# A change to a kernel

A Trainium2 kernel in raw Bass. Each change is traced through the code before it is run; then its result is given, and at the end why.

## The inputs

From the reference program:

~~~python
D_MODEL = 1024
BATCH = 1
SEQ = 256
DEPTH = 2
MIX_WIDTH = D_MODEL
HEAD_DIM = 64
ATTN_WIDTH = D_MODEL // 2
N_Q_HEADS = ATTN_WIDTH // HEAD_DIM
N_KV_HEADS = N_Q_HEADS // 4
KV_WIDTH = N_KV_HEADS * HEAD_DIM
WINDOW = 128
BLOCK = 128
ROPE_THETA = 500000.0
ROPE_DIM = HEAD_DIM // 4
CONV_WIDTH = D_MODEL // 4
CONV_K = 3
POOL_WIDTH = D_MODEL // 4
POOL_WINDOWS = (2, 4, 8, 16)
POOL_GROUP = POOL_WIDTH // len(POOL_WINDOWS)
IN_WIDTH = ATTN_WIDTH + 2 * KV_WIDTH + 3 * CONV_WIDTH + POOL_WIDTH
IN_SPLITS = (ATTN_WIDTH,
             ATTN_WIDTH + KV_WIDTH,
             ATTN_WIDTH + 2 * KV_WIDTH,
             ATTN_WIDTH + 2 * KV_WIDTH + CONV_WIDTH,
             ATTN_WIDTH + 2 * KV_WIDTH + 2 * CONV_WIDTH,
             ATTN_WIDTH + 2 * KV_WIDTH + 3 * CONV_WIDTH)
PEER_HEADS = 8
PEER_NKEYS = 128
PEER_EXPERTS = PEER_NKEYS * PEER_NKEYS
PEER_QDIM = 256
PEER_TOPK = 16
PEER_CHUNK = 128
EPS = 1e-6
MASK_VALUE = -1e30
RMS_EPS = 1e-6
Q_BLOCK = 128
def setup_inputs(seed=0):
    out = dict(first_inputs(seed))
    for name, value in second_inputs(seed + 1).items():
        if name != "x":
            out[name + "_2"] = value
    return out
def setup_inputs(seed=0):
    import zlib
    import numpy as np
    out = dict(_drawn_inputs(seed))
    spreads = {}
    factors = {'norm1_g': 3.192,
     'norm2_g': 20.043,
     'q_norm_g': 8.0,
     'k_norm_g': 8.0,
     'attn_sink': 8.0,
     'mla_q_norm_2': 5.907,
     'mla_kv_norm_2': 2.963,
     'pool_scale': 2.942,
     'rel_bias_2': 3.349,
     'norm_mix_post_2': 6.021,
     'norm_mlp_pre_2': 5.667,
     'norm_mlp_post_2': 6.268,
     'diff_lambda_2': 6.849,
     'diff_subln_2': 8.0}
    for name, (base, spread) in spreads.items():
        noise = np.random.default_rng([zlib.crc32(name.encode()), seed]).standard_normal(out[name].shape)
        drawn = base * np.exp(spread * noise) if base else spread * noise
        out[name] = __import__('jax').numpy.asarray(drawn.astype(out[name].dtype))
    for name, factor in factors.items():
        out[name] = (out[name] * factor).astype(out[name].dtype)
    return out
~~~

## The kernel

This version passes the check below. Parts that the changes do not touch are left out, as marked.

~~~python
from contextlib import ExitStack
import numpy as np
import concourse.bass as bass
from concourse import mybir
F32 = mybir.dt.float32
F32R = mybir.dt.float32r
I32 = mybir.dt.int32
U32 = mybir.dt.uint32
ALU = mybir.AluOpType
ACT = mybir.ActivationFunctionType
X = mybir.AxisListType.X
P = 128
D = 1024
S = 256
T = S // P
KD = D // P
DEPTH = 2
# ... lines 18 to 23 left out
NKEYS = 128
PLACES = 2
HALVES = ((0, 0), (0, 1), (1, 0))
# ... lines 27 to 29 left out
DH, MH, LH = 4, 4, 8
NOPE, ROPE2, VD = 64, 32, 64
LQ = NOPE + ROPE2
# ... lines 33 to 35 left out
BW = 512
# ... lines 37 to 41 left out
ARENA = 39424
N_CONSTS = 7
ROUND_MAGIC = 1.5 * 2 ** 23
class Ring:
    def __init__(self, full, free, uses, per_full=1):
        self.full, self.free, self.per_full = full, free, per_full
        self.at, self.per, self.base = {}, {}, {}
# ... lines 49 to 55 left out
    def buf(self, block, name):
        return self.at[block, name][0]
    def count(self, block, l, name):
        return self.base[block] + l * self.per[block] + self.at[block, name][1] + 1
    def free_at(self, block, l, name):
        return self.free[self.buf(block, name)], self.count(block, l, name)
    def full_at(self, block, l, name, more=0):
        return self.full[self.buf(block, name)], (self.count(block, l, name) + more) * self.per_full
    def emptied_at(self, block, l, name):
        return self.free[self.buf(block, name)], self.count(block, l, name) + 1
    def full_sem(self, block, name):
        return self.full[self.buf(block, name)]
    def free_sem(self, block, name):
        return self.free[self.buf(block, name)]
class Signal:
    def __init__(self, sem, a=0, b=0, step=1, primed=0):
        self.sem, self.step, self.primed = sem, step, primed
        self.per = {"a": a, "b": b}
        self.base = {"a": 0, "b": DEPTH * a}
    def at(self, block, l, k):
        return self.sem, (self.base[block] + l * self.per[block] + k) * self.step + self.primed
    def two_before(self, block, l, k):
        return self.sem, self.base[block] + l * self.per[block] + k
class Region:
    def __init__(self, tensor, start=0):
        self.t, self.at = tensor, start
    def take(self, *shape):
        n = int(np.prod(shape))
        v = self.t[:, self.at:self.at + n]
        self.at += n
        if len(shape) == 2:
            v = v.rearrange("p (a b) -> p a b", a=shape[0])
        elif len(shape) == 3:
            v = v.rearrange("p (a b c) -> p a b c", a=shape[0], b=shape[1])
        elif len(shape) == 4:
            v = v.rearrange("p (a b c d) -> p a b c d", a=shape[0], b=shape[1], c=shape[2])
        return v
def spread(ap, axis, n):
    v = ap.unsqueeze(axis)
    shape = list(v.shape)
    shape[axis] = n
    return v.broadcast_to(shape)
# ... lines 98 to 104 stand in the diff
ACCS = {
    "a": [f"ada{i}" for i in range(12)] + [f"in{i}" for i in range(4)] + ["pool0", "pool1"]
         + [f"sc{i}" for i in range(4)] + ["out0", "out1", "wq0", "s0", "wq1", "s1", "wq2", "s2", "wq3", "s3"],
# ... lines 108 to 112 left out
TURNS = {
    "a": [f"h1_{i}" for i in range(4)] + ["keys", "q0", "q1", "k"] + [f"pv{g}" for g in range(4)]
         + ["mix0", "mix1"] + [f"h2_{i}" for i in range(4)] + ["pairs0", "pairs1"],
    "b": [f"h_{i}" for i in range(4)] + [f"pv{g}" for g in range(4)] + ["cq", "ckv", "pv4", "pv5"]
         + [f"qm{i}" for i in range(4)] + [f"km{i}" for i in range(4)] + [f"pv{g}" for g in range(6, 10)]
# ... lines 118 to 127 stand in the diff
    for _name in SLABS[_block]:
# ... lines 129 to 132 left out
    "b": [f"pt{g}_{i}" for g in range(10) for i in range(2)],
# ... lines 134 to 140 stand in the diff
    with ctx:
        def sem(name):
            return ctx.enter_context(nc.semaphore(name))
        def sb(name, shape, dt=F32):
            return ctx.enter_context(nc.sbuf_tensor(name, shape, dt))
        acc = ctx.enter_context(nc.psum_tensor("acc", [P, 2, 4, S], F32))
        prob_ps = ctx.enter_context(nc.psum_tensor("prob_ps", [P, 2, 512], F32))
        turn_ps = ctx.enter_context(nc.psum_tensor("turn_ps", [P, 2, 512], F32))
        y_ps = acc[:].rearrange("p b (n x) s -> p b n (x s)", n=2)
        slabs = Ring([sem("slab_full0"), sem("slab_full1")], [None, None], SLABS, per_full=32)
        accs = Ring([sem("acc_full0"), sem("acc_full1")], [sem("acc_free0"), sem("acc_free1")], ACCS)
        turns = Ring([sem("turn_full0"), sem("turn_full1")], [sem("turn_free0"), sem("turn_free1")], TURNS)
# ... lines 153 to 158 left out
        v_hi = Signal(sem("v_hi"), a=NKEYS)
        v_lo = Signal(sem("v_lo"), a=NKEYS)
        c_exp = sem("c_exp")
# ... lines 162 to 168 stand in the diff
        rstd_ready = Signal(sem("rstd_ready"), a=3, b=6)
# ... lines 170 to 180 left out
        gated_rows = Signal(sem("gated_rows"), a=S // TOKG)
# ... lines 182 to 188 stand in the diff
        gelu_done = Signal(sem("gelu_done"), a=NKEYS)
        wt_ready = Signal(sem("wt_ready"), a=NKEYS)
        v_used = Signal(sem("v_used"), a=NKEYS)
        u_in = [Signal(sem(f"u_in{q}"), a=NKEYS // PLACES, step=16) for q in range(PLACES)]
        v_in = [Signal(sem(f"v_in{q}"), a=NKEYS // PLACES, step=16) for q in range(PLACES)]
# ... lines 194 to 211 left out
        passed = {e: sem(f"passed_{e}") for e in ("sp", "pe", "dve", "pool")}
        x = sb("x", [P, T, D])
        ident = sb("ident", [P, P])
        iota = sb("iota", [P, P])
        small = sb("small", [P, 1024])
        with ExitStack() as first:
            arena, slab, hT = (first.enter_context(nc.sbuf_tensor(n, shape, F32)) for n, shape in
                               (("arena", [P, ARENA]), ("slab", [P, 2, 4096]), ("hT", [P, KD, S])))
        with ExitStack() as second:
            def half(name, shape, dt=F32R):
                return second.enter_context(nc.sbuf_tensor(name, shape, dt))
# ... lines 223 to 228 left out
        expert_u = slab[:, 0, 0:2 * D].rearrange("p (q d) -> p q d", q=PLACES)
# ... lines 230 to 304 left out
        rd = Region(arena)
        bn = rd.take(T, D)
        wpre, wpost, wmpre, wmpost = rd.take(D), rd.take(D), rd.take(D), rd.take(D)
# ... lines 308 to 312 left out
        qk_at = rd.at
# ... lines 314 to 316 left out
        dv, mv = rd.take(T, 512), rd.take(T, 512)
        cc = rd.take(T, 416)
        g_at = rd.at
        gates = rd.take(T, NB * D)
# ... lines 321 to 328 stand in the diff
        pTb = rd.take(2, 4, 2, P)
        relu_b = Region(arena, rd.at - 2048).take(2, 4, S)
# ... lines 331 to 333 left out
        cqT, ckvT = rd.take(2, S), rd.take(S)
        assert rd.at <= ARENA, rd.at
        with ExitStack() as third:
            def place(name, *shape, dt=F32R):
                return third.enter_context(nc.sbuf_tensor(name, [P, *shape], dt))
# ... lines 339 to 343 left out
            place("beside_relu", hi_at - uT_at - 2 * (FF // P) * S, dt=F32)
            w_hi2 = place("w_hi2", 2048)
# ... lines 346 to 351 stand in the diff
        flip = Region(arena, g_at).take(P)
        onehot = Region(arena, g_at + 128).take(512)
# ... lines 354 to 358 left out
        def acc_nat(b, n=512):
            return acc[:, b].rearrange("p (t x) s -> p t (x s)", t=2)[:, :, 0:n]
# ... lines 361 to 388 left out
        def slab_at(name, block):
            return slab[:, slabs.buf(block, name), :]
# ... lines 391 to 402 left out
            sp.sem_inc(passed["sp"], 1)
        def load_halves(sp, block, name, halves):
            for dst, src in halves:
                sp.dma_start(dst, src).then_inc(slabs.full_sem(block, name), 16)
        def packed(block, l, name, n=4096, k=None, width=512):
            src = io[f"pack_{block}"][l][:, PACK_AT[block][name]:PACK_AT[block][name] + n]
            dst = slab_at(name, block)
            if k is None:
                return [(dst[:, a:a + n // 2], src[:, a:a + n // 2]) for a in (0, n // 2)]
            dst = dst.rearrange("p (k n) -> p k n", n=512)[:, 0:k, 0:width]
            src = src.rearrange("p (k n) -> p k n", k=k)
            return [(dst[:, a:a + k // 2], src[:, a:a + k // 2]) for a in (0, k // 2)]
        def slabs_a(sp, l):
            for i, name in enumerate(SLABS["a"]):
                wait_slab_free(sp, "a", l, i)
                if name == "in3":
                    halves = packed("a", l, name, n=2048, k=KD, width=256)
# ... lines 420 to 426 stand in the diff
            for q in range(PLACES):
# ... lines 428 to 434 stand in the diff
                sp.wait_ge(*v_lo.at("a", l, i - 1))
                sp.sem_inc(passed["sp"], 1)
# ... lines 437 to 452 left out
        def mlp_high(u):
# ... lines 454 to 459 stand in the diff
                    sp.wait_ge(*mlp_half.at("b", l, MLP.index(name) - 1))
                    sp.sem_inc(passed["sp"], 1)
                else:
# ... lines 463 to 472 stand in the diff
                    s = MLP.index(name)
                    dst, src = slab_at(name, "b"), mlp_source(name, l)
                    sp.dma_start(dst[:, 0:2048], src(0)).then_inc(slabs.full_sem("b", name), 16)
                    if s >= 2:
                        wait_slab_free(sp, "b", l, i)
                    sp.dma_start(dst[:, 2048:4096], src(1)).then_inc(slabs.full_sem("b", name), 16)
# ... lines 479 to 482 left out
        def _(sp):
            sp.dma_start(x[:], io["x"][0].rearrange("(t p) d -> p t d", p=P)).then_inc(x_in, 16)
# ... lines 485 to 487 left out
                sp.sem_inc(passed["sp"], 1)
# ... lines 489 to 492 left out
                sp.sem_inc(passed["sp"], 1)
# ... lines 494 to 497 left out
        def _(pe):
# ... lines 499 to 507 left out
            def gemm_nat(block, l, use, name=None, a=0, n=512, lhs=None):
                name = name or use
                w = w8(block, name)
                pe.wait_ge(*slabs.full_at(block, l, name))
                pe.wait_ge(*accs.free_at(block, l, use))
                dst = acc_nat(accs.buf(block, use))
                matmul_nat(dst, hT if lhs is None else lhs, lambda k: w(k, a, n), n)\
                    .then_inc(accs.full_sem(block, use), 1)
# ... lines 516 to 519 left out
            def gemm_T(block, l, use):
                w = w8(block, use)
                pe.wait_ge(*slabs.full_at(block, l, use))
                pe.wait_ge(*accs.free_at(block, l, use))
# ... lines 524 to 529 stand in the diff
                for i, src in enumerate(blocks):
                    ins = pe.transpose(turn_ps[0:rows, b, i * P:i * P + P], src, ident[:])
                ins.then_inc(turns.full_sem(block, use), 1)
# ... lines 533 to 536 left out
            def wait_turned(block, l, *uses):
                for u in uses:
                    pe.wait_ge(*turns.emptied_at(block, l, u))
            def score(block, l, g):
                d = group(block, g)
                use = f"sc{g}"
                pe.wait_ge(*accs.free_at(block, l, use))
# ... lines 544 to 579 left out
            with pe.Fori(0, DEPTH) as l:
# ... lines 581 to 684 left out
                        ins.then_inc(gates_full.sem, 1)
# ... lines 686 to 701 stand in the diff
                    if not (isinstance(i, int) and i < 2):
# ... lines 703 to 707 left out
                    ins.then_inc(am_full.sem, 1)
                def combine(i, m, first=False, last=False):
# ... lines 710 to 718 left out
                        ins.then_inc(y_full.sem, 1)
# ... lines 720 to 739 stand in the diff
                combine(NKEYS - 2, 2)
                combine(NKEYS - 1, 3, last=True)
# ... lines 742 to 754 left out
            with pe.Fori(0, DEPTH) as l:
# ... lines 756 to 789 stand in the diff
                turn("b", l, "ckv", [bt[:, t, 0:P] for t in range(T)])
# ... lines 791 to 821 stand in the diff
                         rows=LQ)
                pe.wait_ge(*qk_ready.at("b", l, 4))
                for i in range(4):
                    turn("b", l, f"km{i}", [kf[:, t, (2 * i + c) * LQ:(2 * i + c + 1) * LQ] for c in range(2) for t in range(T)],
# ... lines 826 to 840 stand in the diff
# ... lines 841 to 847 left out
                for c in range(NB):
                    wait_turned("b", l, f"bt{2 * c}", f"bt{2 * c + 1}")
                    pe.wait_ge(*slabs.full_at("b", l, f"br{c}"))
                    w = slab_at(f"br{c}", "b").rearrange("p (k n) -> p k n", k=4)
                    for n in range(GC):
                        use = f"br{c}_{n}"
                        pe.wait_ge(*accs.free_at("b", l, use))
# ... lines 855 to 902 left out
        def keep_turned(eng, block, l, use, dst, rows=P, n=512):
            eng.wait_ge(*turns.full_at(block, l, use))
            src = turn_ps[0:rows, turns.buf(block, use), 0:n]
            if len(dst.shape) == 3:
                src = src.rearrange("p (k s) -> p k s", k=dst.shape[1])
            copy(eng, dst, src).then_inc(turns.free_sem(block, use), 1)
        def copy(eng, dst, src):
            return eng.copy(dst, src) if eng is nc.scalar else eng.tensor_copy(dst, src)
# ... lines 911 to 916 left out
        def _(act):
            act = nc.scalar
            def load(sem, dst, src):
                act.dma_start(dst, src).then_inc(sem, 16)
            def wide(row, n):
                return row.unsqueeze(0).broadcast_to([P, n])
# ... lines 923 to 955 left out
            with act.Fori(0, DEPTH) as l:
# ... lines 957 to 1008 left out
                act.copy(hTr[:, 0], hT[:]).then_inc(htr_hi.sem, 1)
# ... lines 1010 to 1013 left out
                act.wait_ge(*turns.emptied_at("a", l, "pairs1"))
                with act.Fori(0, S // TOKG // STEP) as it:
                    for j in range(STEP):
                        n = it * STEP + j
# ... lines 1018 to 1026 stand in the diff
                        act.wait_ge(*wt_ready.at("a", l, i - 1))
                    act.activation(ga[:, m % 2, :], prob_ps[:, m % 2, 0:S], ACT.Gelu).then_inc(gelu_done.sem, 1)
                def v_high(i, m, place):
                    act.wait_ge(*v_in[m % 2].at("a", l, place + 1))
# ... lines 1031 to 1046 stand in the diff
                v_high(NKEYS - 1, 3, (NKEYS - 1) // 2)
# ... lines 1048 to 1059 left out
            act.wait_ge(t5_done, 8)
# ... lines 1061 to 1076 stand in the diff
                    use = f"g{i}"
# ... lines 1078 to 1124 stand in the diff
                for c in range(NB):
                    keep_turned(act, "b", l, f"bt{2 * c}", brT[:, 4 * c:4 * c + 2])
# ... lines 1127 to 1130 left out
                def slab_high(i):
                    act.wait_ge(*slabs.full_at("b", l, MLP[i]))
                    for u in (2 * i, 2 * i + 1):
                        if u >= 3:
                            before = MLP[(u - 3) // 2]
# ... lines 1136 to 1187 left out
        def _(dve_):
# ... lines 1189 to 1305 left out
            with dve.Fori(0, DEPTH) as l:
# ... lines 1307 to 1458 left out
                    dve.drain()
# ... lines 1460 to 1467 stand in the diff
                    g = ga[:, m % 2, :]
# ... lines 1469 to 1499 left out
            dve.tensor_copy(t5row[0:8, :], acc_nat(0)[0:8, 0, :]).then_inc(t5_kept, 1)
# ... lines 1501 to 1505 left out
            with dve.Fori(0, DEPTH) as l:
# ... lines 1507 to 1514 stand in the diff
                dve.tensor_tensor(prod, d4[:, :, 0], d4[:, :, 1], ALU.mult)
# ... lines 1516 to 1518 left out
                dve.wait_ge(*lam_exp.at("b", l, 1))
# ... lines 1520 to 1530 stand in the diff
                mean_squares(cc[:, :, 0:QR], bt2, QR)
# ... lines 1532 to 1540 left out
                keep_turned(dve, "b", l, "ckv", ckvT, n=S)
# ... lines 1542 to 1547 stand in the diff
                dve.wait_ge(*rstd_ready.at("b", l, 3))
                oh = ob[:, :, 0:BW].rearrange("p t (h e) -> p t h e", e=P)
# ... lines 1550 to 1557 left out
                dve.wait_ge(*accs.emptied_at("b", l, "uq1"))
                q4 = qn.rearrange("p t (h e) -> p t h e", e=LQ)
                rt = [bn[:, i // 2, 256 * (i % 2):256 * (i % 2) + 256].rearrange("p (t h e) -> p t h e", t=T, h=LH) for i in range(4)]
                rotate(q4[:, :, :, NOPE:NOPE + 16], q4[:, :, :, NOPE + 16:LQ], cosB, sinB, rt).then_inc(qk_ready.sem, 1)
                dve.wait_ge(*accs.emptied_at("b", l, "misc1"))
# ... lines 1563 to 1565 left out
                rotate(k1, k2, cosB, sinB, rt)
# ... lines 1567 to 1572 stand in the diff
                for t in range(T):
# ... lines 1574 to 1585 stand in the diff
                    attended("b", l, g)
# ... lines 1587 to 1589 left out
                for c in range(NB):
                    for n in range(GC):
                        use, cols = f"br{c}_{n}", slice(512 * n, 512 * n + 512)
                        dve.wait_ge(*accs.full_at("b", l, use))
                        if c == 0 and n == 0:
                            dve.wait_ge(*accs.emptied_at("b", l, "g5"))
# ... lines 1596 to 1620 left out
                for g in (1, 3):
# ... lines 1622 to 1627 stand in the diff
                scaled("b", l, 5, bn, x, wmpre).then_inc(h_ready.sem, 1)
                def slab_low(i):
                    for u in (2 * i, 2 * i + 1):
                        dve.wait_ge(*mlp_hi.at("b", l, u + 1))
                        dve.tensor_tensor(mlp_operand(u, 1), mlp_raw(MLP[i])(u % 2), mlp_high(u).bitcast(F32),
                                          ALU.subtract).then_inc(mlp_lo.sem, 1)
                slab_low(0)
                for g in range(4):
                    dve.wait_ge(*hm_hi.at("b", l, g + 1))
                    hi, lo = (r[:, 2 * g:2 * g + 2].rearrange("p k s -> p (k s)") for r in hm_r)
                    dve.tensor_tensor(lo, turn_ps[:, turns.buf("b", f"hm_{g}"), :], hi.bitcast(F32), ALU.subtract)\
                        .then_inc(turns.free_sem("b", f"hm_{g}"), 1)
# ... lines 1640 to 1655 left out
def constants():
# ... lines 1657 to 1661 left out
    for g, w in enumerate((2, 4, 8, 16)):
        for t in range(S):
            lo, hi = max(t - w // 2, 0), min(t + w // 2, S)
# ... lines 1665 to 1674 left out
    return {
# ... lines 1676 to 1682 left out
        "k_freqs": np.concatenate([500000.0 ** (-np.arange(0, 16, 2) / 16), 10000.0 ** (-np.arange(16) * 2.0 / 32)]).astype(np.float32),
# ... lines 1684 to 1689 stand in the diff
        parts = []
        for name in SLABS["a"]:
# ... lines 1692 to 1694 left out
        out.append(np.concatenate(parts, axis=1))
    return np.stack(out)
def folded(w):
    return w.reshape(-1, P, w.shape[1]).transpose(1, 0, 2).reshape(P, -1)
def pack_b(w):
    cols = {"dq": 0, "dk": 512, "dv": 1024, "mq": 1536, "mk": 2048, "mv": 2560, "misc": 3072}
    out = []
    for l in range(DEPTH):
        parts = []
        for name in SLABS["b"]:
# ... lines 1705 to 1714 stand in the diff
                a = 512 * int(name[2:])
                parts.append(folded(w["w_out_2"][l][:, a:a + 512]))
# ... lines 1717 to 1719 left out
            else:
                a = 512 * int(name[2:])
                parts += [folded(w["w_down_2"][l][a:a + 512, 512 * h:512 * h + 512]) for h in range(2)]
# ... lines 1723 to 1734 stand in the diff
        a = np.ascontiguousarray(a)
        arrays[f"in_{name}"] = a
        io[name] = nc.dram_tensor(f"in_{name}", a.shape, mybir.dt.from_np(a.dtype), kind="ExternalInput").ap()
# ... lines 1738 to 1741 left out
~~~

## The check

Each version is built for the chip and then run in the instruction-level simulator with its race detector on. The run must end, and the outputs must be finite and agree with the reference within bounds. A version can fail by a data race, a semaphore race, a deadlock, NaN or inf, wrong values, a read of memory that it has not written, or a refusal by the build. The simulator fills memory that was never written with NaN and refuses most reads of bytes that still belong to an earlier tile. The race detector takes semaphore waits and drains, with what follows from them, as order. Queue order serves between TensorE's matmuls and transposes, except in the row-tile case below; on another engine it does not order a compute instruction's write after an earlier compute instruction's read, whatever the distance. It also counts as data races, when nothing orders them, two engines on one PSUM bank and 32-partition quadrant, reads included; two matmuls from different row tiles of one tiling mode into one bank and quadrant; and two Pool instructions in which different Q7 cores both read or both write the same 16 partitions, the cores being counted from each operand's start partition. A wait on an engine's compute instruction covers its earlier compute instructions. Most reads of SBUF or PSUM bytes last written under another tensor's name are refused, padding included.

## Change 1, to the kernel above

~~~diff
--- before.py
+++ after.py
@@ -98,7 +98,7 @@
 SLABS = {
     "a": [f"ada{i}" for i in range(12)] + [f"in{i}" for i in range(4)] + ["out0", "out1"]
          + [f"wq{i}" for i in range(4)],
-    "b": ["dq", "dk", "dv", "mq", "mk", "mv", "misc", "g0", "uq", "g1", "ukv", "g2", "g3", "g4", "g5"]
+    "b": ["dq", "dk", "dv", "mq", "mk", "mv", "misc"] + [f"g{i}" for i in range(6)]
          + [f"br{c}" for c in range(NB)] + ["wo0", "wo1"] + [f"up{i}" for i in range(8)]
          + [f"dn{i}" for i in range(8)],
 }
@@ -118,10 +118,12 @@
          + [f"bt{i}" for i in range(6)] + [f"mx_{i}" for i in range(4)] + [f"hm_{i}" for i in range(4)],
 }
 MLP = SLABS["b"][-16:]
+PROJ = SLABS["b"][:13]
+TURNED = ("dq", "dk", "mq", "mk")
 def slab_widths(block, name):
     if block == "a":
         return KD * 256 if name == "in3" else 4096
-    return {"misc": KD * 416, "uq": 2 * 768, "ukv": 1024}.get(name, 4096)
+    return {"misc": KD * 416}.get(name, 4096)
 PACK_AT = {}
 for _block in SLABS:
     PACK_AT[_block], _at = {}, 0
@@ -134,7 +136,7 @@
 }
 SLAB_ENDS = {
     "a": {},
-    "b": {"misc": "misc1", "uq": "uq1", "ukv": "ukv1", "br0": "br0_1", "br1": "br1_1", "br2": "br2_1", "dn7": "dn1"},
+    "b": {"misc": "misc1", "br0": "br0_1", "br1": "br1_1", "br2": "br2_1", "dn7": "dn1"},
 }
 def two_blocks(nc, io, out):
     ctx = ExitStack()
@@ -162,7 +164,13 @@
         angle_ready = sem("angle_ready")
         trig_done = sem("trig_done")
         half_ready = sem("half_ready")
-        params = Signal(sem("params"), a=14, b=8, step=16)
+        params = Signal(sem("params"), a=14, b=5, step=16)
+        post_gains = Signal(sem("post_gains"), b=3, step=16)
+        up_weights = Signal(sem("up_weights"), b=4, step=16)
+        h_hi = Signal(sem("h_hi"), b=4)
+        proj_hi = Signal(sem("proj_hi"), b=26)
+        proj_lo = Signal(sem("proj_lo"), b=26)
+        proj_half = Signal(sem("proj_half"), b=13)
         mod_bias = Signal(sem("mod_bias"), a=1, step=16)
         pre_gain = Signal(sem("pre_gain"), b=1, step=16)
         var_ready = Signal(sem("var_ready"), a=3, b=6)
@@ -182,7 +190,6 @@
         plain_rows = Signal(sem("plain_rows"), a=S // TOKG)
         gates_full = Signal(sem("gates_full"), a=S // TOKG, primed=2)
         gates_kept = Signal(sem("gates_kept"), a=S // TOKG, primed=2)
-        ut_full = Signal(sem("ut_full"), a=NKEYS)
         ut_act = Signal(sem("ut_act"), a=NKEYS)
         ut_dve = Signal(sem("ut_dve"), a=NKEYS)
         am_full = Signal(sem("am_full"), a=NKEYS)
@@ -321,8 +328,10 @@
         uT_at = g_at
         q_at = rd.at
         qn = rd.take(T, LH * LQ)
+        kf_at = rd.at
+        kf = rd.take(T, LH * LQ)
         kv = rd.take(T, LH * 128)
-        kf = rd.take(T, LH * LQ)
+        wuq = Region(arena, kf_at).take(2, LH * LQ)
         brT = Region(arena, q_at).take(12, S)
         ob = rd.take(T, NB * BW)
         smb = rd.take(2, 4, S)
@@ -346,6 +355,13 @@
             place("beside_high", ARENA - hi_at - 2048, dt=F32)
             slab_lo = place("slab_lo", 2, 4096)
             hm_lo_r = place("hm_lo_r", KD, S)
+        with ExitStack() as fourth:
+            arena_r, slab_r, hT_hi = (fourth.enter_context(nc.sbuf_tensor(n, shape, F32R)) for n, shape in
+                                      (("arena_r", [P, ARENA]), ("slab_r", [P, 2, 4096]), ("hT_hi", [P, KD, S])))
+        hT_lo = Region(arena_r, T * D).take(KD, S)
+        late, heads_a, heads_b, values_dv = T * D + 2 * D, qk_at, qk_at + 2048, qk_at + 4096
+        hi_places = [g_at + 2048 * (u % 3) for u in range(14)]
+        hi_places += [late, heads_a, values_dv, heads_b, late, heads_a, values_dv, late, q_at, values_dv, late, q_at]
         w_hi = [w_hi01[:, 0], w_hi01[:, 1], w_hi2[:]]
         hm_r = [hm_hi_r, hm_lo_r]
         skewed = Region(arena, q_at).take(8, T, S)
@@ -420,7 +436,7 @@
                 else:
                     halves = packed("a", l, name)
                 load_halves(sp, "a", name, halves)
-            u = io["peer_u"][l].rearrange("(n p) d -> n p d", p=P)
+            u = io["peer_u"][l]
             v = io["peer_v"][l].rearrange("(n p) d -> n p d", p=P)
             sp.wait_ge(*accs.full_at("a", l, "wq2"))
             sp.sem_inc(passed["sp"], 1)
@@ -428,7 +444,7 @@
                 sp.dma_start(expert_u[:, q], u[q]).then_inc(u_in[q].sem, 16)
                 sp.dma_start(expert_v[:, q], v[q]).then_inc(v_in[q].sem, 16)
             def next_u(i, q):
-                sp.wait_ge(*ut_full.at("a", l, i - 1))
+                sp.wait_ge(*ut_dve.at("a", l, i - 1))
                 sp.sem_inc(passed["sp"], 1)
                 sp.dma_start(expert_u[:, q], u[i]).then_inc(u_in[q].sem, 16)
             def next_v(i, q):
@@ -454,6 +470,23 @@
             return w_hi[u % 3].rearrange("p (k n) -> p k n", k=KD if u < 16 else 4)
         def mlp_operand(u, part):
             return mlp_high(u) if part == 0 else mlp_raw(MLP[u // 2], slab_lo)(u % 2)
+        def proj_half_of(tensor, u):
+            name = PROJ[u // 2]
+            v = tensor[:, slabs.buf("b", name), :].rearrange("p (k n) -> p k n", k=KD)
+            if name in TURNED:
+                return v[:, :, 256 * (u % 2):256 * (u % 2) + 256]
+            return v[:, 4 * (u % 2):4 * (u % 2) + 4, 0:416 if name == "misc" else 512]
+        def proj_raw(u):
+            return proj_half_of(slab, u)
+        def proj_low(u):
+            return proj_half_of(slab_r, u)
+        def proj_high(u):
+            name = PROJ[u // 2]
+            v = arena_r[:, hi_places[u]:hi_places[u] + 2048]
+            v = v.rearrange("p (k n) -> p k n", k=KD if name in TURNED else 4)
+            return v[:, :, 0:416] if name == "misc" else v
+        def proj_operand(u, part):
+            return proj_low(u) if part else proj_high(u)
         def slabs_b(sp, l):
             for i, name in enumerate(SLABS["b"]):
                 if name in MLP[2:]:
@@ -463,10 +496,6 @@
                     wait_slab_free(sp, "b", l, i)
                 if name == "misc":
                     halves = packed("b", l, name, n=KD * 416, k=KD, width=416)
-                elif name == "uq":
-                    halves = packed("b", l, name, n=2 * 768)
-                elif name == "ukv":
-                    halves = packed("b", l, name, n=1024)
                 else:
                     halves = packed("b", l, name)
                 if name[:2] in ("up", "dn"):
@@ -524,6 +553,35 @@
                 for j in range(4):
                     ins = columns_T(acc[:, accs.buf(block, use), j, :], w, hT, j * P)
                 ins.then_inc(accs.full_sem(block, use), 1)
+            hT_r = (hT_hi, hT_lo)
+            def proj_T(l, name):
+                u0 = 2 * PROJ.index(name)
+                pe.wait_ge(*accs.free_at("b", l, name))
+                for h in range(2):
+                    pe.wait_ge(*proj_lo.at("b", l, u0 + h + 1))
+                    for j in range(2):
+                        for k in range(KD):
+                            for n, (wp, hp) in enumerate(HALVES):
+                                ins = pe.matmul(acc[:, accs.buf("b", name), 2 * h + j, :],
+                                                proj_operand(u0 + h, wp)[:, k, j * P:j * P + P], hT_r[hp][:, k, :],
+                                                start=(k == 0 and n == 0), stop=(k == KD - 1 and n == 2))
+                    ins.then_inc(*((accs.full_sem("b", name), 1) if h else (proj_half.sem, 1)))
+            def proj_nat(l, use, name, a=0, n=512, again=False):
+                u0 = 2 * PROJ.index(name)
+                pe.wait_ge(*accs.free_at("b", l, use))
+                dst = acc_nat(accs.buf("b", use))
+                for h in range(2):
+                    pe.wait_ge(*proj_lo.at("b", l, u0 + h + 1))
+                    for t in range(T):
+                        for k in range(4):
+                            for m, (wp, hp) in enumerate(HALVES):
+                                ins = pe.matmul(dst[:, t, 0:n], hT_r[hp][:, 4 * h + k, t * P:t * P + P],
+                                                proj_operand(u0 + h, wp)[:, k, a:a + n],
+                                                start=(h == 0 and k == 0 and m == 0), stop=(h == 1 and k == 3 and m == 2))
+                    if h:
+                        ins.then_inc(accs.full_sem("b", use), 1)
+                    elif not again:
+                        ins.then_inc(proj_half.sem, 1)
             def turn(block, l, use, blocks, rows=P):
                 pe.wait_ge(*turns.free_at(block, l, use))
                 b = turns.buf(block, use)
@@ -686,16 +744,6 @@
                 pe.wait_ge(*gates_kept.at("a", l, S // TOKG))
                 pe.wait_ge(*accs.emptied_at("a", l, "s3"))
                 wait_turned("a", l, "pairs0", "pairs1")
-                def turn_u(i, m):
-                    u = expert_u[:, m % 2]
-                    pe.wait_ge(*u_in[m % 2].at("a", l, i // 2 + 1 if isinstance(i, int) else loop_var[0] * 2 + (3 + m // 2)))
-                    if not (isinstance(i, int) and i == 0):
-                        pe.wait_ge(*ut_act.at("a", l, i))
-                        pe.wait_ge(*ut_dve.at("a", l, i))
-                    for k in range(KD):
-                        ins = pe.transpose(turn_ps[:, k // 4, (k % 4) * P:(k % 4 + 1) * P], u[:, k * P:k * P + P], ident[:])
-                    ins.then_inc(ut_full.sem, 1)
-                loop_var = [None]
                 def activations(i, m):
                     pe.wait_ge(*ut_act.at("a", l, i + 1))
                     pe.wait_ge(*ut_dve.at("a", l, i + 1))
@@ -720,20 +768,14 @@
                     else:
                         ins.then_inc(v_used.sem, 1)
                 pe.wait_ge(*htr_lo.at("a", l, 1))
-                turn_u(0, 0)
-                turn_u(1, 1)
                 activations(0, 0)
-                turn_u(2, 2)
                 activations(1, 1)
                 combine(0, 0, first=True)
-                turn_u(3, 3)
                 activations(2, 2)
                 combine(1, 1)
                 with pe.Fori(0, NKEYS // 4 - 1) as it:
-                    loop_var[0] = it
                     for j in range(4):
                         i = it * 4 + (3 + j)
-                        turn_u(i + 1, (4 + j) % 4)
                         activations(i, (3 + j) % 4)
                         combine(i - 1, (2 + j) % 4)
                 activations(NKEYS - 1, 3)
@@ -756,34 +798,34 @@
                 pe.wait_ge(*h_ready.at("b", l, 1))
                 turn_rows("b", l, "h_", bn)
                 wait_turned("b", l, "h_2", "h_3")
-                gemm_T("b", l, "dq")
-                gemm_T("b", l, "dk")
+                proj_T(l, "dq")
+                proj_T(l, "dk")
                 pe.wait_ge(*accs.emptied_at("b", l, "dq"))
                 pe.wait_ge(*accs.emptied_at("b", l, "dk"))
                 score("b", l, 0)
-                gemm_nat("b", l, "dv")
+                proj_nat(l, "dv", "dv")
                 turn_probs("b", l, 0)
                 pe.wait_ge(*accs.emptied_at("b", l, "dv"))
                 score("b", l, 1)
                 values("b", l, 0)
-                gemm_T("b", l, "mq")
+                proj_T(l, "mq")
                 turn_probs("b", l, 1)
                 score("b", l, 2)
                 values("b", l, 1)
-                gemm_T("b", l, "mk")
+                proj_T(l, "mk")
                 turn_probs("b", l, 2)
                 score("b", l, 3)
                 values("b", l, 2)
-                gemm_nat("b", l, "mv")
+                proj_nat(l, "mv", "mv")
                 turn_probs("b", l, 3)
                 pe.wait_ge(*accs.emptied_at("b", l, "mk"))
                 score("b", l, 4)
                 values("b", l, 3)
-                gemm_nat("b", l, "misc0", "misc", 0, 384)
+                proj_nat(l, "misc0", "misc", 0, 384)
                 pe.wait_ge(*accs.emptied_at("b", l, "mv"))
                 turn_probs("b", l, 4)
                 score("b", l, 5)
-                gemm_nat("b", l, "misc1", "misc", 384, 32)
+                proj_nat(l, "misc1", "misc", 384, 32, again=True)
                 pe.wait_ge(*qk_ready.at("b", l, 1))
                 turn("b", l, "cq", [bt2[:, t, c * P:c * P + P] for c in range(2) for t in range(T)])
                 pe.wait_ge(*qk_ready.at("b", l, 2))
@@ -791,31 +833,28 @@
                 values("b", l, 4)
                 turn_probs("b", l, 5)
                 values("b", l, 5)
-                gemm_nat("b", l, "g0")
+                proj_nat(l, "g0", "g0")
                 wait_turned("b", l, "cq", "ckv")
-                pe.wait_ge(*slabs.full_at("b", l, "uq"))
-                wq2 = slab_at("uq", "b")[:, 0:2 * 768].rearrange("p (k n) -> p k n", k=2)
+                pe.wait_ge(*up_weights.at("b", l, 4))
                 for i, (a, n) in enumerate(((0, 512), (512, 256))):
                     use = f"uq{i}"
                     pe.wait_ge(*accs.free_at("b", l, use))
                     dst = acc_nat(accs.buf("b", use))
                     for t in range(T):
                         for k in range(2):
-                            ins = pe.matmul(dst[:, t, 0:n], cqT[:, k, t * P:t * P + P], wq2[:, k, a:a + n],
+                            ins = pe.matmul(dst[:, t, 0:n], cqT[:, k, t * P:t * P + P], wuq[:, k, a:a + n],
                                             start=(k == 0), stop=(k == 1))
                     ins.then_inc(accs.full_sem("b", use), 1)
-                gemm_nat("b", l, "g1")
-                pe.wait_ge(*slabs.full_at("b", l, "ukv"))
-                wkv = slab_at("ukv", "b")
+                proj_nat(l, "g1", "g1")
                 for i in range(2):
                     use = f"ukv{i}"
                     pe.wait_ge(*accs.free_at("b", l, use))
                     dst = acc_nat(accs.buf("b", use))
                     for t in range(T):
-                        ins = pe.matmul(dst[:, t, :], ckvT[:, t * P:t * P + P], wkv[:, 512 * i:512 * i + 512],
+                        ins = pe.matmul(dst[:, t, :], ckvT[:, t * P:t * P + P], ob[:, i, 2 * BW:3 * BW],
                                         start=True, stop=True)
                     ins.then_inc(accs.full_sem("b", use), 1)
-                gemm_nat("b", l, "g2")
+                proj_nat(l, "g2", "g2")
                 pe.wait_ge(*qk_ready.at("b", l, 3))
                 for i in range(4):
                     turn("b", l, f"qm{i}", [qn[:, t, (2 * i + c) * LQ:(2 * i + c + 1) * LQ] for c in range(2) for t in range(T)],
@@ -826,15 +865,15 @@
                          rows=LQ)
                 wait_turned("b", l, "km2", "km3")
                 score("b", l, 6)
-                gemm_nat("b", l, "g3")
+                proj_nat(l, "g3", "g3")
                 turn_probs("b", l, 6)
                 score("b", l, 7)
                 values("b", l, 6)
-                gemm_nat("b", l, "g4")
+                proj_nat(l, "g4", "g4")
                 turn_probs("b", l, 7)
                 score("b", l, 8)
                 values("b", l, 7)
-                gemm_nat("b", l, "g5")
+                proj_nat(l, "g5", "g5")
                 turn_probs("b", l, 8)
                 score("b", l, 9)
                 values("b", l, 8)
@@ -1018,9 +1057,11 @@
                         act.wait_ge(*gates_full.at("a", l, n + 1))
                         src = prob_ps[:, j % 2, :].rearrange("p (q e) -> p e q", q=TOKG)
                         act.copy(G[:, :, bass.ds(n * TOKG, TOKG)], src).then_inc(gates_kept.sem, 1)
-                def u_high(i, m):
-                    act.wait_ge(*ut_full.at("a", l, i + 1))
-                    act.copy(utr[:, m % 2, 0], turn_ps[:].rearrange("p b s -> p (b s)")).then_inc(ut_act.sem, 1)
+                def u_high(i, m, place):
+                    act.wait_ge(*u_in[m % 2].at("a", l, place + 1))
+                    if not (isinstance(i, int) and i < 2):
+                        act.wait_ge(*am_full.at("a", l, i - 1))
+                    act.copy(utr[:, m % 2, 0], expert_u[:, m % 2]).then_inc(ut_act.sem, 1)
                 def gelu(i, m):
                     act.wait_ge(*am_full.at("a", l, i + 1))
                     if not (isinstance(i, int) and i < 2):
@@ -1031,16 +1072,16 @@
                     if not (isinstance(i, int) and i == 0):
                         act.wait_ge(*v_used.at("a", l, i))
                     act.copy(vr[:, 0], expert_v[:, m % 2]).then_inc(v_hi.sem, 1)
-                u_high(0, 0)
+                u_high(0, 0, 0)
                 act.wait_ge(*htr_lo.at("a", l, 1))
                 for i in range(3):
-                    u_high(i + 1, i + 1)
+                    u_high(i + 1, i + 1, (i + 1) // 2)
                     gelu(i, i)
                     v_high(i, i, i // 2)
                 with act.Fori(0, NKEYS // 4 - 1) as it:
                     for j in range(4):
                         i = it * 4 + (3 + j)
-                        u_high(i + 1, j)
+                        u_high(i + 1, j, it * 2 + (4 + j) // 2)
                         gelu(i, (3 + j) % 4)
                         v_high(i, (3 + j) % 4, it * 2 + (3 + j) // 2)
                 gelu(NKEYS - 1, 3)
@@ -1061,16 +1102,39 @@
             with act.Fori(0, DEPTH) as l:
                 pr = params.sem
                 load(pre_gain.sem, wpre, wide(io["norm_mix_pre_2"][l], D))
-                for dst, name in ((wpost, "norm_mix_post_2"), (wmpre, "norm_mlp_pre_2"),
-                                  (wmpost, "norm_mlp_post_2")):
-                    load(pr, dst, wide(io[name][l], D))
                 load(pr, subln, wide(io["diff_subln_2"][l], P))
                 load(pr, cqg, wide(io["mla_q_norm_2"][l], QR))
                 load(pr, ckvg, wide(io["mla_kv_norm_2"][l], KVR))
                 load(pr, dlam.rearrange("p a e -> p (a e)"), wide(io["diff_lambda_2"][l].rearrange("a e -> (a e)"), 4 * HD))
                 load(pr, lamc, wide(io["k_lam"][l], 2))
-                for g in (0, 2):
-                    keep_turned(act, "b", l, f"h_{g}", hT[:, 2 * g:2 * g + 2, :])
+                for k in range(2):
+                    load(up_weights.sem, wuq[:, k], io["mla_w_uq_2"][l][k * P:k * P + P])
+                for i in range(2):
+                    load(up_weights.sem, ob[:, i, 2 * BW:3 * BW], io["mla_w_ukv_2"][l][:, 512 * i:512 * i + 512])
+                def proj_split(u):
+                    name = PROJ[u // 2]
+                    act.wait_ge(*slabs.full_at("b", l, name))
+                    before = u - 3 if u < 14 else {18: 14, 19: 15, 20: 16, 21: 18, 23: 20, 24: 21, 25: 22}.get(u, -1)
+                    if before >= 0 and before % 2 == 0:
+                        act.wait_ge(*proj_half.at("b", l, before // 2 + 1))
+                    elif before >= 0:
+                        use = PROJ[before // 2]
+                        act.wait_ge(*accs.full_at("b", l, SLAB_ENDS["b"].get(use, use)))
+                    if u == 15:
+                        act.wait_ge(*accs.full_at("b", l, "sc3"))
+                    elif u == 16:
+                        act.wait_ge(*turns.full_at("b", l, "pv5"))
+                    elif u == 17:
+                        act.wait_ge(*accs.full_at("b", l, "sc5"))
+                    elif u == 22:
+                        act.wait_ge(*turns.full_at("b", l, "km3"))
+                    act.copy(proj_high(u), proj_raw(u)).then_inc(proj_hi.sem, 1)
+                for u in range(3):
+                    proj_split(u)
+                for g in range(4):
+                    act.wait_ge(*turns.full_at("b", l, f"h_{g}"))
+                    act.copy(hT_hi[:, 2 * g:2 * g + 2].rearrange("p k s -> p (k s)"),
+                             turn_ps[:, turns.buf("b", f"h_{g}"), :]).then_inc(h_hi.sem, 1)
                 act.wait_ge(*lam_dot.at("b", l, 1))
                 act.activation(lexp, ldot, ACT.Exp).then_inc(lam_exp.sem, 1)
                 def gate_kept(i):
@@ -1078,47 +1142,73 @@
                     act.wait_ge(*accs.full_at("b", l, use))
                     act.activation(gates[:, :, 512 * i:512 * i + 512], nat("b", use), ACT.Tanh, scale=0.5)\
                         .then_inc(accs.free_sem("b", use), 1)
+                proj_split(3)
                 keep_acc("b", l, "dq", (dqT, whole("b", "dq")))
+                proj_split(4)
+                proj_split(5)
                 keep_acc("b", l, "dk", (dkT, whole("b", "dk")))
                 exps("b", l, 0)
+                proj_split(6)
+                proj_split(7)
                 keep_acc("b", l, "dv", (dv, nat("b", "dv")))
                 keep_probs(act, "b", l, 0, 0)
                 exps("b", l, 1)
+                proj_split(8)
+                proj_split(9)
                 keep_acc("b", l, "mq", (mqT, whole("b", "mq")))
                 keep_probs(act, "b", l, 1, 0)
                 act.wait_ge(*turns.full_at("b", l, "pv0"))
                 exps("b", l, 2)
+                proj_split(10)
+                proj_split(11)
                 keep_acc("b", l, "mk", (mkT, whole("b", "mk")))
                 keep_probs(act, "b", l, 2, 0)
                 exps("b", l, 3)
+                proj_split(12)
+                proj_split(13)
                 keep_acc("b", l, "mv", (mv, nat("b", "mv")))
                 keep_probs(act, "b", l, 3, 0)
                 exps("b", l, 4)
+                proj_split(14)
+                proj_split(15)
                 keep_acc("b", l, "misc0", (cc[:, :, 0:384], nat("b", "misc0", 384)))
                 keep_probs(act, "b", l, 4, 0)
                 exps("b", l, 5)
                 keep_acc("b", l, "misc1", (cc[:, :, 384:416], nat("b", "misc1", 32)))
                 keep_turned(act, "b", l, "cq", cqT)
                 keep_probs(act, "b", l, 5, 0)
+                proj_split(16)
+                proj_split(17)
                 gate_kept(0)
                 keep_acc("b", l, "uq0", (qn[:, :, 0:512], nat("b", "uq0")))
                 keep_acc("b", l, "uq1", (qn[:, :, 512:768], nat("b", "uq1", 256)))
+                proj_split(18)
+                proj_split(19)
                 gate_kept(1)
                 keep_acc("b", l, "ukv0", (kv[:, :, 0:512], nat("b", "ukv0")))
                 keep_acc("b", l, "ukv1", (kv[:, :, 512:1024], nat("b", "ukv1")))
+                proj_split(20)
+                proj_split(21)
                 gate_kept(2)
                 for i in (0, 2):
                     keep_turned(act, "b", l, f"qm{i}", qmT[0:LQ, 2 * i:2 * i + 2], rows=LQ)
                 for i in (0, 2):
                     keep_turned(act, "b", l, f"km{i}", kmT[0:LQ, 2 * i:2 * i + 2], rows=LQ)
                 exps("b", l, 6)
+                proj_split(22)
+                proj_split(23)
                 gate_kept(3)
                 keep_probs(act, "b", l, 6, 0)
                 exps("b", l, 7)
+                proj_split(24)
+                proj_split(25)
                 gate_kept(4)
                 keep_probs(act, "b", l, 7, 0)
                 exps("b", l, 8)
                 gate_kept(5)
+                for dst, name in ((wpost, "norm_mix_post_2"), (wmpre, "norm_mlp_pre_2"),
+                                  (wmpost, "norm_mlp_post_2")):
+                    load(post_gains.sem, dst, wide(io[name][l], D))
                 keep_probs(act, "b", l, 8, 0)
                 exps("b", l, 9)
                 keep_probs(act, "b", l, 9, 0)
@@ -1460,8 +1550,8 @@
                 dve.wait_ge(*gates_kept.at("a", l, S // TOKG))
                 def u_low(i, m):
                     dve.wait_ge(*ut_act.at("a", l, i + 1))
-                    dve.tensor_tensor(utr[:, m % 2, 1], turn_ps[:].rearrange("p b s -> p (b s)"),
-                                      utr[:, m % 2, 0].bitcast(F32), ALU.subtract).then_inc(ut_dve.sem, 1)
+                    dve.tensor_tensor(utr[:, m % 2, 1], expert_u[:, m % 2], utr[:, m % 2, 0].bitcast(F32),
+                                      ALU.subtract).then_inc(ut_dve.sem, 1)
                 def weighted(i, m):
                     dve.wait_ge(*gelu_done.at("a", l, i + 1))
                     row = G[:, i, :] if isinstance(i, int) else G[:, bass.ds(i, 1), :].rearrange("p a s -> p (a s)")
@@ -1507,8 +1597,18 @@
                 mean_squares(x, bn, D).then_inc(var_ready.sem, 1)
                 dve.wait_ge(*pre_gain.at("b", l, 1))
                 scaled("b", l, 1, bn, x, wpre).then_inc(h_ready.sem, 1)
-                for g in (1, 3):
-                    keep_turned(dve, "b", l, f"h_{g}", hT[:, 2 * g:2 * g + 2, :])
+                def proj_rest(*halves):
+                    for u in halves:
+                        dve.wait_ge(*proj_hi.at("b", l, u + 1))
+                        dve.tensor_tensor(proj_low(u), proj_raw(u), proj_high(u).bitcast(F32), ALU.subtract)\
+                            .then_inc(proj_lo.sem, 1)
+                proj_rest(0, 1, 2)
+                for g in range(4):
+                    dve.wait_ge(*h_hi.at("b", l, g + 1))
+                    hi, lo = (r[:, 2 * g:2 * g + 2].rearrange("p k s -> p (k s)") for r in (hT_hi, hT_lo))
+                    dve.tensor_tensor(lo, turn_ps[:, turns.buf("b", f"h_{g}"), :], hi.bitcast(F32), ALU.subtract)\
+                        .then_inc(turns.free_sem("b", f"h_{g}"), 1)
+                proj_rest(3)
                 dve.wait_ge(*params.at("b", l, params.per["b"]))
                 d4 = dlam.rearrange("p (a b) e -> p a b e", a=2)
                 prod = bt[:, 0, 0:2 * HD].rearrange("p (a e) -> p a e", a=2)
@@ -1520,11 +1620,14 @@
                 dve.tensor_tensor(neglam, lexp[:, 1:2], lexp[:, 0:1], ALU.subtract)
                 dve.drain()
                 dve.tensor_tensor(neglam, neglam, lamc[:, 0:1], ALU.subtract)
+                proj_rest(4, 5)
                 masked("b", l, 0)
                 for g in range(4):
+                    proj_rest(6 + 2 * g, 7 + 2 * g)
                     sums("b", l, g)
                     masked("b", l, g + 1)
                     attended("b", l, g)
+                proj_rest(14, 15)
                 sums("b", l, 4)
                 masked("b", l, 5)
                 dve.wait_ge(*accs.emptied_at("b", l, "misc0"))
@@ -1542,6 +1645,7 @@
                 attended("b", l, 4)
                 sums("b", l, 5)
                 attended("b", l, 5)
+                proj_rest(16, 17)
                 dve.drain()
                 sq3 = bn[:, :, 0:512]
                 square_means(sq3, ob[:, :, 0:BW], T * DH, P).then_inc(var_ready.sem, 1)
@@ -1567,6 +1671,7 @@
                 dve.wait_ge(*accs.emptied_at("b", l, "ukv0"))
                 dve.wait_ge(*accs.emptied_at("b", l, "ukv1"))
                 dve.sem_inc(passed["dve"], 1)
+                proj_rest(18, 19)
                 kf4 = kf.rearrange("p t (h e) -> p t h e", e=LQ)
                 kv4 = kv.rearrange("p t (h e) -> p t h e", e=128)
                 dve.drain()
@@ -1574,12 +1679,15 @@
                     dve.tensor_copy(kf4[:, t, :, 0:NOPE], kv4[:, t, :, 0:NOPE])
                     ins = dve.tensor_copy(kf4[:, t, :, NOPE:LQ], spread(cc[:, t, 384:416], 1, LH))
                 ins.then_inc(qk_ready.sem, 1)
+                proj_rest(20, 21)
                 for i in (1, 3):
                     keep_turned(dve, "b", l, f"qm{i}", qmT[0:LQ, 2 * i:2 * i + 2], rows=LQ)
                 for i in (1, 3):
                     keep_turned(dve, "b", l, f"km{i}", kmT[0:LQ, 2 * i:2 * i + 2], rows=LQ)
                 masked("b", l, 6)
                 for g in range(6, 10):
+                    if g < 8:
+                        proj_rest(10 + 2 * g, 11 + 2 * g)
                     sums("b", l, g)
                     if g < 9:
                         masked("b", l, g + 1)
@@ -1622,6 +1730,7 @@
                     keep_turned(dve, "b", l, f"mx_{g}", hT[:, 2 * g:2 * g + 2, :])
                 dve.wait_ge(*accs.emptied_at("b", l, "wo0"))
                 dve.wait_ge(*accs.emptied_at("b", l, "wo1"))
+                dve.wait_ge(*post_gains.at("b", l, 3))
                 add_normed(4, wpost)
                 dve.drain()
                 mean_squares(x, bn, D).then_inc(var_ready.sem, 1)
@@ -1684,6 +1793,8 @@
         "k_neghalf": np.full(32, -0.5, np.float32),
         "k_lam": np.array([[v, 1.0 - v] for v in lam], np.float32),
     }
+def turned_blocks(u):
+    return u.reshape(DEPTH, NKEYS, NKEYS, KD, P).transpose(0, 1, 4, 3, 2).reshape(DEPTH, NKEYS, P, D)
 def pack_a(w):
     out = []
     for l in range(DEPTH):
@@ -1705,10 +1816,6 @@
             if name in cols or name[0] == "g":
                 a = cols[name] if name in cols else 3488 + 512 * int(name[1:])
                 parts.append(folded(w["w_in_2"][l][:, a:a + (416 if name == "misc" else 512)]))
-            elif name == "uq":
-                parts.append(folded(w["mla_w_uq_2"][l]))
-            elif name == "ukv":
-                parts.append(folded(w["mla_w_ukv_2"][l]))
             elif name.startswith("br"):
                 parts.append(folded(w["w_branch_2"][l][int(name[2:])]))
             elif name.startswith("wo"):
@@ -1723,12 +1830,13 @@
         out.append(np.concatenate(parts, axis=1))
     return np.stack(out)
 PACKED_A = ("w_ada", "w_in", "w_out", "peer_wq")
-PACKED_B = ("w_in_2", "mla_w_uq_2", "mla_w_ukv_2", "w_branch_2", "w_out_2", "w_up_2", "w_down_2")
+PACKED_B = ("w_in_2", "w_branch_2", "w_out_2", "w_up_2", "w_down_2")
 def kernel(**inputs):
     import concourse.bacc as bacc
     from concourse.bass_utils import run_bass_kernel_spmd
     nc = bacc.Bacc("TRN2", target_bir_lowering=False, num_devices=1)
     arrays, io = {}, {}
+    inputs["peer_u"] = turned_blocks(np.asarray(inputs["peer_u"]))
     inputs["pack_a"] = pack_a({n: np.asarray(inputs.pop(n)) for n in PACKED_A})
     inputs["pack_b"] = pack_b({n: np.asarray(inputs.pop(n)) for n in PACKED_B})
     for name, a in {**inputs, **constants()}.items():
~~~

### Trace

1. The hunks, in order.
- `SLABS["b"]` drops `uq` and `ukv`. `PROJ` (13 names) and `TURNED` are new. `slab_widths` and `SLAB_ENDS` shrink to match.
- Semaphores: `params` b=5, `post_gains` b=3, `up_weights` b=4, `h_hi`, `proj_hi`, `proj_lo`, `proj_half`. `ut_full` goes.
- Arena: `kf` moves before `kv`, and `wuq` lies on `kf`. The fourth views are `arena_r`, `slab_r`, `hT_hi`, with `hT_lo` and `hi_places`.
- SP: `u` arrives pre-turned, and `next_u` waits on `ut_dve`. The `uq` and `ukv` loads go.
- PE: `proj_T` and `proj_nat` use three float32r products. `turn_u` goes. The up weights are read from `wuq` and `ob`.
- ACT: `u_high` reads `expert_u`. `proj_split(0..25)` is spread over block b, and the post gains load late.
- DVE: `u_low` reads `expert_u`. `proj_rest` is spread over block b, `hT_lo` is written, and a `post_gains` wait is added.
- Host: `turned_blocks`, with packing changed to match.

2. Expert loop of block a. Does the removed `turn_u` take away a needed wait? `u_high(i)` writes slot `m % 2` of `utr` and waits `am_full.at(i - 1)`. For i=2 that is one increment, so unit 0's matmuls are done. For i=4 it is three, units 0 to 2. PE's waits on `gates_kept`, `s3` and the pairs remain before `activations(0, 0)`.

3. Input counts there. `u_high(i + 1, j, it * 2 + (4 + j) // 2)` with it=0, j=0 is unit 4, place 2, so `u_in[0]` must show three loads (units 0, 2, 4). With j=3 it is unit 7, place 3, four loads on `u_in[1]`. The last trip, it=30, j=3, is unit 127, place 63, 64 loads. All agree. `next_u(2, 0)` waits `ut_dve` at 1, and that increment follows both ACT's copy and DVE's subtraction of unit 0.

4. Values of the new layout: `transpose(0, 1, 4, 3, 2)` gives [l, i, p, k, e], the same bytes that the eight PE transposes gave. Both operands of `u_low` are in SBUF from partition 0, so the quadrants match.

5. Block b counts. After `pre_gain` five loads raise `params`, and b=5. Four raise `up_weights`, and three `post_gains`. `proj_half` rises once a name, because `misc1` passes `again=True`: 13. These agree.

6. Arena places. `hT_lo` starts at 2048 and is 2048 long, over `wpre` and `wpost`. Is `wpre` still being read? `scaled(...)` increments `h_ready`, PE turns after that, ACT raises `h_hi`, and only then does DVE write `hT_lo`. `wpost` is loaded after `gate_kept(5)`, whose wait on `g5` covers the last matmul that reads `hT_lo`. Units 0 to 13 rotate through the 6144 columns of `gates`, and `u - 3` is the earlier occupant: unit 3 waits `proj_half` at 1, unit 4 waits full `dq`.

7. Later places: unit 22 at `q_at` waits full `km3`, after which `qn` and `kf` are read. The heads and values places rest on lines 314 to 316, left out, so those are not judged.

8. Progress of block b, first layer. Does each `proj_rest` on DVE find its `proj_split` reachable on ACT? ACT's queue starts:
- `for u in range(3): proj_split(u)`, so `proj_hi` reaches 3;
- four copies into `hT_hi`, so `h_hi` reaches 4;
- `act.wait_ge(*lam_dot.at("b", l, 1))`, then the `lexp` activation;
- only afterwards `proj_split(3)`, the fourth `proj_hi`.

9. DVE's queue in the same stretch:
- `proj_rest(0, 1, 2)`, satisfied by `proj_hi` 1 to 3;
- four `hT_lo` subtractions, satisfied by `h_hi` 1 to 4;
- `proj_rest(3)`, whose first line is `dve.wait_ge(*proj_hi.at("b", l, u + 1))`, a wait for 4;
- then the `params` wait, the product of `dlam`'s rows into `prod`, and later `dve.wait_ge(*lam_exp.at("b", l, 1))`.

10. Who raises `lam_dot`? ACT's activation reads `ldot`, whose source is `prod`. The printed multiply that makes `prod` stands after `proj_rest(3)`, and the wait for `lam_exp` follows it. The lines between, 1516 to 1518, are left out, but the dot product cannot be signalled truthfully before `prod` exists. So DVE waits for `proj_hi` = 4, which ACT gives only past its `lam_dot` wait, and ACT waits for `lam_dot`, which DVE gives only past the `proj_hi` wait.

11. Could the count be met otherwise? `proj_hi` is `Signal(sem("proj_hi"), b=26)`, base 0 and primed 0, and its only printed increment is in `proj_split`. Three calls precede the wait. A surplus from an earlier layer is impossible at l=0. Each engine is a separate instruction stream that synchronizes through semaphores, as the Trainium skill's architecture page states, and the Trainium skill's PSUM page calls the ScalarE and VectorE queues strict FIFO. Neither later instruction can overtake.

12. Could PE release either side? PE can finish the first half of `dq`, raising `proj_half` to 1, and the second half with `proj_lo` 2. That satisfies the inner wait of `proj_split(3)`, which ACT has not reached. PE then finishes the first half of `dk` on `proj_lo` 3 and stops for `proj_lo` 4. The cycle stays closed.

13. Rest of block b, briefly. From `proj_split(4)` on, splits and rests alternate in compatible order: `proj_rest(4, 5)` precedes `masked(0)`, and both ACT splits precede `exps` 0. Unit 13 waits `proj_half` at 6, the first half of `mv`, for which PE needs `proj_lo` 11 and earlier scores. No second cycle was found.

14. Weighing: no fault was found in block a, so the run should reach block b. There the ring between `proj_rest(3)` and the `lam_dot` wait forms in the first layer on every schedule, ahead of anything in the later arena places. The forecast is a hang, with ACT on `lam_dot` and DVE on `proj_hi`. The residual doubt is the unseen line that raises `lam_dot`.

Verdict before the run: it deadlocks (chance of passing: 4 in 100).

### Result

The version deadlocked.

~~~text
DeadlockException: Deadlock detected!
simulate(): machine quiescent with 43 timeline(s) still parked — deadlock:
  core 0 I-2494: parked on SemWait { wait: SyncWait { sync_type: semaphore, id: 130, ant_name: Some("proj_lo"), wait_mode: sem_ge_reg, wait_value: None, wait_reg: Some("PE_tmp_2491") }, receive_overhead_ns: 29 }
  core 0 I-2511: parked
~~~

## Trying a fix

Step 10 found this ring. The printed park, PE's I-2494 on `proj_lo`, is its downstream victim; its count sits in a register and the list is cut at I-2511. Moving ACT's `proj_split(3)` ahead of its `lam_dot` wait gives `proj_rest(3)` its fourth `proj_hi` and needs only `proj_half` 1.

~~~diff
--- before.py
+++ after.py
@@ -1136,4 +1136,5 @@
                     act.copy(hT_hi[:, 2 * g:2 * g + 2].rearrange("p k s -> p (k s)"),
                              turn_ps[:, turns.buf("b", f"h_{g}"), :]).then_inc(h_hi.sem, 1)
+                proj_split(3)
                 act.wait_ge(*lam_dot.at("b", l, 1))
                 act.activation(lexp, ldot, ACT.Exp).then_inc(lam_exp.sem, 1)
@@ -1143,5 +1144,4 @@
                     act.activation(gates[:, :, 512 * i:512 * i + 512], nat("b", use), ACT.Tanh, scale=0.5)\
                         .then_inc(accs.free_sem("b", use), 1)
-                proj_split(3)
                 keep_acc("b", l, "dq", (dqT, whole("b", "dq")))
                 proj_split(4)
~~~

`proj_split(3)` now needs the `dk` slab and the first half of `dq`, for which `proj_lo` 1 and the four turned tiles suffice; neither needs `lam_dot`. The number of `proj_hi` increments stays 26 and unit order is kept. The later splits and rests pair without a ring. The risk is a hidden race at the start of the second layer, where early loads and splits enter arena places whose previous readers stand in left-out lines. Chance of passing: 66 in 100.

The patched version passed the check.

The run confirms that unit 3's split, moved above ACT's `lam_dot` wait, opens the ring, and that the `lam_dot` and `lam_exp` exchange then completes; the feared second-layer race was not reported. The patched version was not run on a chip. Besides `proj_half` 1, `proj_split(3)` waits for the `dk` slab, for which `proj_split(2)` has already waited. The patch cures the fault. The `lexp` activation now queues behind `dq`'s first half; `proj_rest(3)` could instead go below DVE's `lam_exp` wait.

## Why change 1 failed

A wait must not stand in one engine's queue ahead of the signal that the other engine needs before it can answer. This rule comes from the code, together with the Trainium skill's PSUM page, which calls both queues strict FIFO. Before the change, DVE kept its `h_` tiles and went on to the lambda work, with no wait for anything that ACT does after its own lambda wait.

A chip would hang as well: these are semaphore waits that can never be met (not run).

The trace in hindsight. The forecast was right, and steps 9 and 10 decided it. Step 12 foresaw PE stopping "for `proj_lo` 4", which fits the semaphore in the message. Step 10 rested on the left-out `lam_dot` increment; the patched version, which moves only unit 3's split on ACT, settles that doubt. Step 13's search for a second cycle is borne out by the patched version, which keeps the later order. Step 7 left the heads and values places unjudged; the patched version keeps them, so the check accepts them.

To carry over. When a change interleaves a new producer and consumer chain into two engines' in-order queues, list each queue's waits and increments in order, and check that no wait stands ahead of the work whose signal the other engine needs before it can answer.
